# A change to a kernel

A Trainium2 kernel in raw Bass. Each change is traced through the code before it is run; then its result is given, and at the end why.

## The inputs

From the reference program:

~~~python
D_MODEL = 1024
BATCH = 1
SEQ = 512
DEPTH = 2
CHUNK = 64
Q_BLOCK = 128
N_MEM = 256
EPS = 1e-6
DA_HEADS = 4
DA_DIM = 64
DA_VDIM = 2 * DA_DIM
SB_HEADS = 4
SB_DIM = 64
MLA_HEADS = 4
MLA_NOPE = 64
MLA_ROPE = 32
MLA_V = 64
MLA_Q_RANK = 256
MLA_KV_RANK = 128
ROPE_THETA = 10000.0
NUM_BUCKETS = 32
MAX_DISTANCE = 128
MEM_HEADS = 4
MEM_DIM = 64
D_FF = 4 * D_MODEL
MIX_WIDTH = DA_HEADS * DA_VDIM + SB_HEADS * SB_DIM + MLA_HEADS * MLA_V
IN_SIZES = (DA_HEADS * 2 * DA_DIM, DA_HEADS * 2 * DA_DIM, DA_HEADS * DA_VDIM,
            SB_HEADS * SB_DIM, SB_HEADS * SB_DIM, SB_HEADS * SB_DIM,
            MLA_Q_RANK, MLA_KV_RANK, MLA_ROPE)
IN_COLS = sum(IN_SIZES)
HEAD_DIM = 64
N_MIXERS = 2
A_Q_HEADS = 16
A_KV_HEADS = 4
A_HALF_WINDOW = 128
B_GROUPS = ((128, 1), (512, 4), (2048, 16))
B_Q_HEADS = 8
B_KV_HEADS = 2
D_FF_2 = -(-8 * D_MODEL // (3 * 256)) * 256
A_QKV = (A_Q_HEADS + 2 * A_KV_HEADS) * HEAD_DIM
A_OUT = A_Q_HEADS * HEAD_DIM
N_B_LAYERS = DEPTH // 2
def setup_inputs(seed=0):
    out = dict(first_inputs(seed))
    for name, value in second_inputs(seed + 1).items():
        if name != "x":
            out[name + "_2"] = value
    return out
def setup_inputs(seed=0):
    import zlib
    import numpy as np
    out = dict(_drawn_inputs(seed))
    spreads = {}
    factors = {'mix_norm_g': 3.663,
     'da_q_norm_g': 8.0,
     'da_k_norm_g': 8.0,
     'da_subln_g': 8.0,
     'sb_out_g': 7.999,
     'mla_cq_norm_g': 8.0,
     'mla_ckv_norm_g': 6.316,
     'mla_q_norm_g': 8.0,
     'mla_k_norm_g': 8.0,
     'mla_out_g': 8.0,
     'memx_norm_g': 8.0,
     'mem_norm_g': 8.0,
     'mem_q_norm_g': 8.0,
     'mem_k_norm_g': 8.0,
     'ffn_norm_g': 3.57,
     'norm_mix_2': 6.577,
     'norm_ffn_2': 3.848,
     'a_sink_2': 8.0}
    for name, (base, spread) in spreads.items():
        noise = np.random.default_rng([zlib.crc32(name.encode()), seed]).standard_normal(out[name].shape)
        drawn = base * np.exp(spread * noise) if base else spread * noise
        out[name] = jnp.asarray(drawn.astype(out[name].dtype))
    for name, factor in factors.items():
        out[name] = (out[name] * factor).astype(out[name].dtype)
    return out
~~~

## The kernel

This version passes the check below. Parts that the changes do not touch are left out, as marked.

~~~python
import math
from contextlib import ExitStack
import numpy as np
import concourse.bass as bass
from concourse import mybir
F32 = mybir.dt.float32
F32R = mybir.dt.float32r
ACT = mybir.ActivationFunctionType
ALU = mybir.AluOpType
AX = mybir.AxisListType
P = 128
D = 1024
S = 512
KT = D // P
QT = S // P
LAYERS = 2
# ... lines 17 to 21 left out
HD = 64
# ... lines 23 to 44 left out
G_IN, G_UQ, G_OUT, G_MQ, G_MO, G_FF = 3, 25, 32, 40, 42, 50
# ... lines 46 to 49 left out
F_LAYER = F_MIX + 8 * FF_CHUNKS
# ... lines 51 to 62 left out
BANKS = 4
# ... lines 64 to 81 left out
(K_DAQ, K_DAK, K_SBO, K_MLAO, K_MEMQ, K_MEMK, K_SUBLN, K_CKV, K_CQ0, K_CQ1, K_MLAQ, K_MLAK,
 K_ROPEQ, K_ROPEK) = range(14)
KINDS = 12
# ... lines 85 to 175 left out
        self.g_tile = sem("g_tile")
        self.g_evac = sem("g_evac")
# ... lines 178 to 220 left out
class Mix:
    def __init__(self, sem):
# ... lines 223 to 228 left out
        self.sq = sem("mx_sq")
# ... lines 230 to 234 left out
        self.rope = sem("mx_rope")
# ... lines 236 to 291 left out
class Raw:
    def __init__(self, sem):
        self.hi = sem("raw_hi")
        self.lo = sem("raw_lo")
        self.sq = sem("raw_sq")
        self.sum = sem("raw_sum")
        self.rs = sem("raw_rs")
class HeadNorm:
    def __init__(self, sem, kind, turn):
        self.turn = turn
        self.sq = sem(kind + "_sq")
# ... lines 303 to 324 left out
def build(nc, t, out):
    with ExitStack() as ctx:
# ... lines 327 to 332 left out
        HF = nc.alloc_sbuf_tensor_at("HF", [P, 2 * KT, S], F32, offset=h_at)
# ... lines 334 to 337 left out
        PROJ = sb("PROJ", [P, 18, S])
# ... lines 339 to 351 left out
        PTS = sb("PTS", [P, 2, S])
# ... lines 353 to 363 left out
        PC = sb("PC", [P, KINDS + 2, LAYERS, 1])
# ... lines 365 to 373 left out
        PS = ctx.enter_context(nc.psum_tensor("PS", [P, 8, S], F32))
# ... lines 375 to 380 left out
        mix = Mix(sem)
# ... lines 382 to 392 left out
        sums_lhs = lambda x, whole: C[:, (C_WHOLE if whole else C_HALF) - 2 * x:(C_WHOLE if whole else C_HALF) - 2 * x + 32]
        q_nope, q_rope, k_rope = PROJ[:, 4:6, :], PROJ[:, 6, :], PROJ[:, 7, :]
        k_nope = ARENA[:, 0:1024].rearrange("p (t n) -> p t n", t=2)
        roots = lambda n: ARENA[:, 1024 + P * (n % 2):1024 + P * (n % 2) + P]
        eps_l = ARENA[:, 1536:1792].rearrange("p (t i c) -> p t i c", t=2, i=QT)
        cq_lo = ATTR[:, 1536:2560].rearrange("p (t n) -> p t n", t=2)
        sq_kv = RS[:, 1, :]
        sq_cq = SQ
        sq_ya = PTS[:, 0, :], PTS[:, 1, :], RS[:, 0, :], HF[:, 7, :]
        sq_ml = [PTS[:, 0, :], PTS[:, 1, :]] + [HF[:, 13, :], HF[:, 14, :], HF[:, 15, :], HF[:, 5, :]]
        kv_root = SM[:, 0:QT]
        def mem_half(L, lo, k):
            if L:
                return MEMTR[:, k, :] if lo else ATTR[:, N_MEM * k:N_MEM * k + N_MEM]
            return U[:, lo, k // 4, k // 2 % 2, 256 * (k % 2):256 * (k % 2) + 256]
        sq_memk = RS[:, 1, :].rearrange("p (j n) -> p j n", j=2)
        memk_root = RS[0:HD, 0, P:2 * P]
        mem_q = ARENA[:, 0:1024].rearrange("p (t n) -> p t n", t=2)
        sq_memq = RS
        end_sum = RS[:, 1, :]
        end_rs = SM[:, 0:QT]
        SU_X = 2 + MT + 1
        mem_root = ARENA[:, 1024:1024 + P]
        mem_rs = MB[:, 0:16].rearrange("p (i h) -> p i h", i=QT)
        mem_nm = lambda u: MB[:, 16 + 2 * (u % 2):18 + 2 * (u % 2)]
        mem_l = lambda u: MB[:, 20 + 2 * (u % 2):22 + 2 * (u % 2)]
        mem_rl = lambda u: MB[:, 24 + 2 * (u % 2):26 + 2 * (u % 2)]
        mem_p = lambda u, hh: ATT[:, 512 * (u % 2) + N_MEM * hh:512 * (u % 2) + N_MEM * hh + N_MEM]
        dav = VV[:, 0:2048].rearrange("p (i c) -> p i c", i=QT)
# ... lines 422 to 428 stand in the diff
        ml_lsum = lambda u, hh: SM[:, 8 + 2 * u + hh:9 + 2 * u + hh]
        ml_p = lambda u, hh: ATT[:, 1024 * (u % 2) + S * hh:1024 * (u % 2) + S * hh + S]
        ml_pt = lambda u, hh: (SQ if u % 2 else PTS)[:, hh, :]
        av = VV[:, 0:1024].rearrange("p (i c) -> p i c", i=QT)
        bv0 = VV[:, 0:512].rearrange("p (i c) -> p i c", i=QT)
        bv12 = VV[:, 512:1536].rearrange("p (i c) -> p i c", i=DIL)
        h32 = PS[:, BANKS:BANKS + 3, :]
        pa1 = PA[:, 0:64].rearrange("p (k l t o) -> p k l t o", k=4, l=LAYERS, o=1)
        G_MIX, G_MEMX, G_MEM, G_FFN = range(4)
        pa2 = PA[:, 64:96].rearrange("p (k l t) -> p k l t", k=2, l=2)
        pafin = PA[:, 96:104]
        ada_panel = lambda g: PROJ[:, 4 * g:4 * g + 4, :].rearrange("p a n -> p (a n)")
        ada_row = RS[:, 0, :]
        ada_rows = PTS[:, 0, 0:P]
        def ada_pair(h, k):
            return PROJ[:, 8 * (h % 2):8 * (h % 2) + 8, :].rearrange("p a n -> p (a n)").rearrange("p (g x) -> p g x", g=2)[:, :, 256 * k:256 * k + 256]
        def da_steps(u):
            return range(5 * u, 5 * u + 5) if u < 12 else range(60, 66) if u == 12 else range(10 * u - 64, 10 * u - 54)
        def da_dense(u):
            return [x // 8 if x < 64 else 4 + x // 16 for x in da_steps(u) if (x % 8 == 7 if x < 64 else x % 16 == 15)]
        squares = SQ[:, 0, :], SQ[:, 1, :], PTS[:, 0, :], PTS[:, 1, :]
        squares_all = squares + tuple(HF[:, i, :] for i in range(4))
        memf = MEMT[:, :, :].rearrange("p a n -> p (a n)")
        def by_residue(x):
            return x.rearrange("p (j a) -> p a j", a=DIL)
        mods = MOD[:, :].rearrange("p (l c) -> p l c", l=2)
        dbf = DB[:, :, :].rearrange("p a n -> p (a n)")
        nsl_a = C[:, C_SLA:C_SLA + A_Q].rearrange("p (h o) -> p h o", o=1)
        projf = PROJ[:, :, :].rearrange("p a n -> p (a n)")
# ... lines 458 to 654 left out
        def _(pool):
# ... lines 656 to 658 left out
            def split(at):
# ... lines 660 to 663 left out
                pool.tensor_scalar(WH[b][:, :], RAW[b][:, :], 1.0, 1.0, ALU.mult, ALU.mult).then_inc(s.split_hi, 1)
                pool.wait_ge(s.split_hi, at + 1)
                pool.tensor_tensor(WL[b][:, :], RAW[b][:, :], WH[b][:, :].bitcast(F32), ALU.subtract).then_inc(s.split_done, 1)
            def split_part(at, q, x):
                b, c = at % 2, slice(512 * q, 512 * q + 512)
                if q == 0:
                    pool.wait_ge(raw_ready[b], 16 * loads(at))
                    pool.wait_ge(s.panels_begun, at + 2)
                    apart(pool)
                pool.tensor_scalar(WH[b][:, c], RAW[b][:, c], 1.0, 1.0, ALU.mult, ALU.mult).then_inc(s.part_hi, 1)
                pool.wait_ge(s.part_hi, x + 1)
                pool.tensor_tensor(WL[b][:, c], RAW[b][:, c], WH[b][:, c].bitcast(F32), ALU.subtract).then_inc(s.part_lo, 1)
                if q == 3:
                    pool.sem_inc(s.split_hi, 1)
                    pool.wait_ge(s.part_lo, x + 1)
                    pool.sem_inc(s.split_done, 1)
            def memory_split(i):
                y, gain = MEMT[:, i, :], pa1[:, G_MEM, 1, i, :]
                pool.tensor_scalar(mem_half(1, 0, i), y, gain, 1.0, ALU.mult, ALU.mult).then_inc(s.m_hi, 1)
                pool.wait_ge(s.m_hi, KT + 2 * i + 1)
                pool.tensor_scalar(y, y, gain, 1.0, ALU.mult, ALU.mult).then_inc(s.m_hi, 1)
                pool.wait_ge(s.m_hi, KT + 2 * i + 2)
                pool.tensor_tensor(mem_half(1, 1, i), y, mem_half(1, 0, i).bitcast(F32), ALU.subtract).then_inc(s.m_lo, 1)
            for L in range(LAYERS):
                pb = L * PN_LAYER
                for n in range(PN_IN + 8):
                    split(pb + n)
                for n in range(PN_IN + 8, PN_OUT):
                    for q in range(4):
                        split_part(pb + n, q, 16 * L + 4 * (n - PN_IN - 8) + q)
# ... lines 694 to 699 stand in the diff
                for n in range(PN_OUT + 1, PN_LAYER):
                    split(pb + n)
                    i = (n - PN_FF) // 2 - 1
                    if L == 0 and (n - PN_FF) % 2 and 0 <= i < KT:
                        memory_split(i)
            for at in range(PN_A, PN_A + 2):
                split(at)
            pool.wait_ge(s.dist_in, 16)
            for h in range(A_Q):
                pool.tensor_scalar(win_bias(h), near, nsl_a[:, h, :], None, ALU.mult).then_inc(wa.bias, 1)
                if h in (1, 7):
                    split(PN_A + 2 + h // 7)
            pool.wait_ge(s.nsink, 1)
            for p in range(WIN_PAIRS + 1):
                if p < WIN_PAIRS:
                    if p >= 3:
                        pool.wait_ge(wa.pt, 2 * (p - 2))
                    pool.tensor_copy(win_sinks(p), NSINK[:, 2 * (p // QT):2 * (p // QT) + 2, :]).then_inc(wa.sink, 1)
                if p in win_parts:
                    x = win_parts.index(p)
                    split_part(PN_A + 4 + x // 4, x % 4, 16 * LAYERS + x)
            for at in range(PN_A + 9, PN_ALL):
                split(at)
        @block.tensor
        def _(pe):
            mm = pe.matmul
            def begin(at):
                pe.wait_ge(s.split_done, at + 3)
            def panel_t(b, at, tiles, g, bank0=0, n=S, tile_sem=None, evac=None, act=None, between=None):
# ... lines 729 to 805 left out
            def head_sums(a, count, q, last, width=lambda x: S, rows=P, whole=lambda x: False):
                for g in range(4):
                    pe.wait_ge(a.sq, count + 4 * q + g + 1)
# ... lines 809 to 909 left out
            for L in range(LAYERS):
# ... lines 911 to 1022 left out
                    ins.then_inc(da.pt, 1)
                def pv(u):
                    h, i = divmod(u, QT)
                    pe.wait_ge(da.pc, L * 16 + (u + 1))
                    if i == 0 and h:
                        pe.wait_ge(da.y, L * DA_HEADS + h)
                    for c in range(i + 1):
                        ins = mm(PS[:, 5, P * i:P * i + P], dav[:, c, h * P:h * P + P], PTS[:, u % 2, c * P:c * P + P],
                                 start=c == 0, stop=c == i)
                    if i == QT - 1:
                        ins.then_inc(da.o, 1)
                dense, n_units = dense_steps(), DA_HEADS * QT
                for u in range(n_units + 2):
                    steps = da_steps(u) if u < n_units else ()
                    if u < n_units:
                        scores(u)
                    for x in steps[:len(steps) // 2]:
                        next(dense)
                    if u >= 2:
                        pt(u - 2)
                    for x in steps[len(steps) // 2:]:
                        next(dense)
                    if u >= 2:
                        pv(u - 2)
                pe.drain().then_inc(s.left_pe, 1)
                enter(pe, st + 2)
                fb, tn, gu = L * F_LAYER, L * 5, gb + G_UQ
                emptied = lambda n: fb + BANKS + n + 1
                def feed(n):
                    pe.wait_ge(s.f_evac, fb + n + (4 if n == 22 else 3))
# ... lines 1053 to 1059 stand in the diff
                def token_spread(bank, n, row, wide=HD):
                    for c in range(QT):
                        for x in range(P // wide):
                            a = 32 * c + row + x
                            ins = mm(bank[wide * x:wide * x + wide, P * c:P * c + P], ident[:, a:a + 1].to_broadcast([P, wide]), roots(n),
                                     start=True, stop=True)
                    ins.then_inc(s.f_tile, 1)
                for c in range(QT):
                    ins = mm(PS[:, 5, c:c + 1], sq_kv[:, P * c:P * c + P], ones[:, 0:1], start=True, stop=True)
                ins.then_inc(mix.kv_ss, 1)
                b = (pb + PN_UQ) % 2
                begin(pb + PN_UQ)
                def up(n, ks, hi, lo, col):
                    bank = PS[:, n % BANKS, :]
                    pe.wait_ge(s.g_evac, gu + n + 1)
                    for k in range(ks):
                        c = slice(col + 384 * k, col + 384 * k + P)
                        ins = mm(bank, WL[b][:, c], hi(k), start=k == 0, stop=False)
                        if n == 0 and k == 0:
                            ins.then_inc(s.panels_begun, 1)
# ... lines 1080 to 1105 stand in the diff
                    for x, (hh, j) in enumerate(order):
                        r = slice(HD * hh, HD * hh + HD)
                        if x == 5:
                            pe.wait_ge(mix.z2, it + 1)
                        ins = mm(ZP(hh, j), PROJ[r, 10 + tp, P * j:P * j + P], PROJ[r, 8 + tp, P * j:S], start=x < 5, stop=False,
                                 skip_group_check=True)
                        if x == 0:
                            ins.then_inc(mix.z2, 1)
                    for hh, j in order:
                        ins = mm(ZP(hh, j)[:, 0:P], ident_r, sbneg_r, start=False, stop=False, skip_group_check=True)
                    ins.then_inc(mix.z, 1)
                def sb_rest(tp, hh):
                    it = L * 2 + tp
                    if hh == 0 and tp == 0:
                        keep_on(5, 10)
                    elif hh == 0:
                        pe.wait_ge(s.f_evac, fb + OUT_FEED[6] + 3)
                        keep_on(6 + OUT_FEED[6] % 2, 10)
                    pe.wait_ge(mix.sp, it * 8 + hh + 1)
                    for j in (0, 1, 3):
                        mm(ZP(hh, j), ntri, SP(hh, j), start=False, stop=j == QT - 1, skip_group_check=True)
                    if hh:
                        pe.wait_ge(mix.a, it * 2 + 1)
                    else:
                        pe.wait_ge(mix.sp, it * 8 + 2)
                    mm(ZP(hh, 2), ntri, SP(hh, 2), start=False, stop=False, skip_group_check=True)
                    mm(ZP(hh, 2)[:, P:2 * P], nones, SP(hh, 3), start=False, stop=True, skip_group_check=True)
                    for j in range(2):
                        mm(ZP(hh, j)[:, P:2 * P], nones, SP(hh, j + 1)[:, 0:P], start=False, stop=False, skip_group_check=True)
                    last, *both = sb_later(hh)
# ... lines 1136 to 1141 left out
                def sb_values(tp):
                    it = L * 2 + tp
                    pe.wait_ge(mix.a, it * 2 + 2)
                    if tp:
                        pe.wait_ge(mix.y, L * 4 + 1)
                    for j in range(QT):
                        for hh in range(2):
                            v0 = P * tp + HD * hh
                            ins = mm(PS[HD * hh:HD * hh + HD, 5, P * j:S], sbv[:, j, v0:v0 + HD], SP(hh, j), start=j == 0, stop=j == QT - 1)
                    ins.then_inc(mix.o, 1)
                def out_steps():
                    for i in range(KT):
# ... lines 1154 to 1157 left out
                        bank = feed(OUT_FEED[i])
# ... lines 1159 to 1173 left out
                pe.wait_ge(s.g_evac, gu + 7 + BANKS)
                pe.wait_ge(mix.rt, tn + TN_YA + 1)
                sb_scores(0)
                pe.wait_ge(mix.rope, L * 2 + 2)
                for x, y in enumerate((q_rope, k_rope)):
                    mm(feed(5 + x), ROT[:, :], y, start=True, stop=True).then_inc(s.f_tile, 1)
                quart = lambda x: C[:, C_QUART - 4 * x:C_QUART - 4 * x + 32]
                token_sums(TN_ML, 5, [(sums_lhs(0, False), sq_ml[0]), (sums_lhs(1, False), sq_ml[1]), (quart(0), sq_ml[2]),
                                      (quart(1), sq_ml[3]), (sums_lhs(2, False), sq_ml[4]), (sums_lhs(3, False), sq_ml[5]),
# ... lines 1183 to 1185 left out
                for x in range(4):
                    token_spread(feed(10 + x), TN_ML, 2 * x)
                for x in range(2):
                    token_spread(feed(14 + x), TN_ML, 4 * x, MLA_ROPE)
# ... lines 1190 to 1199 left out
                def scores(u):
# ... lines 1201 to 1207 left out
                    for hh in range(2):
                        r = slice(HD * hh, HD * hh + HD)
                        mm(ml_s(u, hh)[:, 0:n], q_nope[r, t, P * i:P * i + P], k_nope[r, t, 0:n], start=True, stop=False)
                    for hh in range(2):
                        r = slice(MLA_ROPE * (2 * t + hh), MLA_ROPE * (2 * t + hh) + MLA_ROPE)
                        mm(ml_s(u, hh)[:, 0:n], q_rope[r, P * i:P * i + P], k_rope[r, 0:n], start=False, stop=False)
# ... lines 1214 to 1225 left out
                def pv(u):
# ... lines 1227 to 1231 left out
                    for c in range(i + 1):
                        for hh in range(2):
                            v0 = P * t + HD * hh
                            ins = mm(PS[HD * hh:HD * hh + HD, 4 + t, P * i:P * i + P], mlv[:, c, v0:v0 + HD],
# ... lines 1236 to 1250 left out
                for u in range(2 * QT):
                    if u + 2 < 2 * QT:
                        scores(u + 2)
                    if u in (2, 3):
                        pe.wait_ge(mix.r, tn + TN_YB + 1)
                        token_spread(feed(19 + u), TN_YB, 2 * (u - 2))
# ... lines 1257 to 1283 left out
                token_spread(feed(23), TN_YC, 0)
# ... lines 1285 to 1290 left out
                token_spread(feed(24), TN_YC + 1, 0)
# ... lines 1292 to 1302 left out
                for k in range(KT):
# ... lines 1304 to 1313 left out
                    pe.wait_ge(raw.sq, L * 16 + k + 1)
# ... lines 1315 to 1417 left out
                for k in range(KT):
# ... lines 1419 to 1428 left out
                    pe.wait_ge(raw.sq, L * 16 + KT + k + 1)
# ... lines 1430 to 1786 left out
        def _(act):
# ... lines 1788 to 1795 left out
            def norm_root(b, sums=7):
                act.wait_ge(s.nsum, b + KT)
                f(RS[:, 0, 0:P], PS[:, sums, 0:P], ACT.Sqrt, scale=1.0 / D, bias=eps).then_inc(s.nrs, 1)
# ... lines 1799 to 1805 left out
            def norm_roots(b, tiles, src, width):
# ... lines 1807 to 1809 left out
                f(RS[:, 0, 0:P], PS[:, 7, 0:P], ACT.Sqrt, scale=1.0 / width, bias=eps).then_inc(s.nrs, 1)
# ... lines 1811 to 1827 left out
            def head_square(a, count, x, y, rows=slice(0, P)):
                if x >= 4:
                    act.wait_ge(a.ss, count // 4 + x // 4)
                f(squares[x % 4][rows, 0:y.shape[1]], y, ACT.Square).then_inc(a.sq, 1)
            def head_roots(a, stage, tiles, width=HD):
                act.wait_ge(a.ss, (stage + 1) * tiles // 4)
                at = 3 * (stage + a.turn)
                f(PS[:, 7, :], PS[:, 7, :], ACT.Sqrt, scale=1.0 / width, bias=eps).then_inc(s.hr, 1)
# ... lines 1836 to 1874 left out
            f(SM[:, SM_MR:SM_MR + MT], SM[:, SM_MS:SM_MS + MT], ACT.Sqrt, scale=1.0 / D, bias=eps).then_inc(s.su_act, 1)
            act.wait_ge(s.su_pc, 1)
            f(SM[:, SM_C:SM_C + KT], PA[:, 104:112], ACT.Silu)
            for i in range(KT):
                act.wait_ge(s.su_tr, i + 1)
                f(mem_half(0, 0, i), PS[:, i % BANKS, 0:N_MEM], ACT.Copy, scale=pa1[:, G_MEM, 0, i, :]).then_inc(s.m_hi, 1)
# ... lines 1881 to 1893 left out
            f(NSINK[:, :, :], SINK[:, :, :], ACT.Copy, scale=-1.0).then_inc(s.nsink, 1)
# ... lines 1895 to 1897 left out
            for L in range(LAYERS):
# ... lines 1899 to 1914 left out
                f(memk_root, PS[0:HD, 3, 0:P], ACT.Sqrt, scale=1.0 / HD, bias=eps[0:HD, :]).then_inc(me.k_rt, 1)
# ... lines 1916 to 1925 left out
                def take_dense(x):
                    bank = 6 + x % 2
                    if x < 2:
                        act.wait_ge(s.g_tile, g + 12 + x + 1)
                        f(sq_cq[:, x, :], PS[:, bank, :], ACT.Square)
                        f(PROJR[:, 12 + x, :], PS[:, bank, :], ACT.Copy, scale=PC[:, K_CQ0 + x, L, :]).then_inc(mix.cq_hi, 1)
# ... lines 1932 to 1936 left out
                    elif x in (4, 5):
                        act.wait_ge(s.g_tile, g + 12 + x + 1)
                        f(PROJ[:, 4 + x, :], PS[:, bank, :], ACT.Copy, scale=HD ** -0.5).then_inc(s.g_evac, 1)
# ... lines 1940 to 1944 left out
                for u in range(n_units + 2):
                    if u < n_units:
                        n = causal(u % QT)
                        y, z = ATT[:, S * (u % SLOTS):S * (u % SLOTS) + n], PS[:, 2 + u % 2, 0:n]
                        for m in range(2):
                            act.wait_ge(da.m, L * 32 + (2 * u + m + 1))
                            f(z if m else y, z if m else y, ACT.Exp, scale=-1.0, bias=nmx(u % 2, 2)[:, m:m + 1],
                              accum_out=lsum(u % 2, 2)[:, m:m + 1]).then_inc(da.e, 1)
                    if u >= 2:
                        n = causal((u - 2) % QT)
                        act.wait_ge(da.pt, L * 16 + (u - 1))
                        f(PTS[:, u % 2, 0:n], PS[:, 4, 0:n], ACT.Copy).then_inc(da.pc, 1)
                    for x in da_dense(u) if u < n_units else ():
                        take_dense(x)
                    if u >= 5 and u % QT == 1:
                        h = u // QT - 1
                        act.wait_ge(da.o, L * DA_HEADS + (h + 1))
                        f(PROJ[:, h, :], PS[:, 5, :], ACT.Copy).then_inc(da.y, 1)
                act.drain().then_inc(s.left_act, 1)
                root_next()
                enter(act, st + 2)
                fb, tn, gu = L * F_LAYER, L * 5, gb + G_UQ
                def square(dst, src):
                    f(dst, src, ACT.Square).then_inc(mix.sq, 1)
                def token_root(n, bank, scale, bias):
                    act.wait_ge(mix.ss, tn + n + 1)
                    f(roots(n), PS[:, bank, 0:P], ACT.Sqrt, scale=scale, bias=bias).then_inc(mix.rt, 1)
                def high(k):
                    act.wait_ge(mix.yn, L * KT + k + 1)
                    f(Hh[:, k, :], PS[:, fed_bank(Y_FEED[k]), :], ACT.Copy).then_inc(mix.yh, 1)
                def taken(n, dst, square_to=None, scale=1.0):
                    bank = PS[:, n % BANKS, :]
                    act.wait_ge(s.g_tile, gu + n + 1)
                    if square_to is not None:
                        square(square_to, bank)
                    return f(dst, bank if len(dst.shape) == 2 else bank.rearrange("p (i c) -> p i c", i=dst.shape[1]), ACT.Copy, scale=scale)
                for x in range(4):
                    square(sq_ya[x], PROJ[:, x, :])
# ... lines 1983 to 2005 stand in the diff
                    act.wait_ge(mix.z, it + 1)
                    if tp:
                        act.wait_ge(mix.o, it)
                    for hh in range(2):
                        f(sb_head(ATT, hh), sb_head(psf, hh), ACT.Abs).then_inc(mix.x, 1)
                    if tp == 0:
                        token_root(TN_ML, 5, 1.0 / MLA_DIM, C[:, C_MLB:C_MLB + 1])
                    for hh in range(2):
                        act.wait_ge(mix.x, it * 6 + hh + 1)
                        f(sb_head(ATT, hh), sb_head(ATT, hh), ACT.Exp, scale=-1.0).then_inc(mix.x, 1)
                    for hh in range(2):
                        act.wait_ge(mix.x, it * 6 + 2 + hh + 1)
                        f(sb_head(ATT, hh), sb_head(ATT, hh), ACT.Ln, bias=1.0).then_inc(mix.x, 1)
                def stick_weights(tp):
                    it = L * 2 + tp
                    for hh in range(2):
                        act.wait_ge(mix.rs, it * 2 + hh + 1)
                        f(sb_head(ATT, hh), sb_head(psf, hh), ACT.Exp).then_inc(mix.a, 1)
                def stick_out(tp):
                    act.wait_ge(mix.o, L * 2 + tp + 1)
                    square(RS[:, tp, :], PS[:, 5, :])
                    f(PROJ[:, 8 + tp, :], PS[:, 5, :], ACT.Copy).then_inc(mix.y, 1)
                stick(0)
                stick_weights(0)
                stick(1)
                stick_out(0)
                stick_weights(1)
                stick_out(1)
                token_root(TN_YB, 5, 1.0 / HD, eps)
                for u in range(-1, 2 * QT):
# ... lines 2036 to 2047 left out
                    if u in (2, 3):
                        high(2 + u)
                    if u == QT + 1:
                        act.wait_ge(mix.po, L * 2 + 1)
                        square(RS[:, 0, :], PS[:, 4, :])
# ... lines 2053 to 2056 left out
                square(RS[:, 1, :], PS[:, 5, :])
                f(PROJ[:, 13, :], PS[:, 5, :], ACT.Copy).then_inc(mix.y, 1)
                high(6)
                token_root(TN_YC + 1, 5, 1.0 / HD, C[:, C_YCB:C_YCB + 1])
                high(7)
                def raw_high(n, g, dst, gain):
                    for i in range(KT):
                        act.wait_ge(s.g_evac, BANKS + g + i + 1)
                        f(dst[:, i, :], X[:, i, :], ACT.Copy, scale=pa1[:, gain, L, i, :]).then_inc(raw.hi, 1)
                        if i >= 4:
                            act.wait_ge(raw.sum, n + i - 3)
                        f(squares[i % 4], X[:, i, :], ACT.Square).then_inc(raw.sq, 1)
                raw_high(L * 16, gb + G_OUT, PROJR, G_MEMX)
                act.wait_ge(s.g_tile, gb + G_MQ + 1)
                f(mem_q[:, 0, :], PS[:, 0, :], ACT.Copy, scale=PC[:, K_MEMQ, L, :]).then_inc(me.q0, 1)
# ... lines 2072 to 2075 left out
                f(mem_root, PS[:, 2, 0:P], ACT.Sqrt, scale=1.0 / HD, bias=C[:, C_MLB:C_MLB + 1]).then_inc(me.rt, 1)
# ... lines 2077 to 2080 left out
                for u in range(2 * QT + 1):
                    if u < 2 * QT:
                        tp, i = divmod(u, QT)
                        for hh in range(2):
                            act.wait_ge(me.nm, L * 8 + u + 1)
                            f(mem_p(u, hh), PS[:, 4 + 2 * (u % 2) + hh, 0:N_MEM], ACT.Exp, scale=mem_rs[:, i, 2 * tp + hh:2 * tp + hh + 1],
# ... lines 2087 to 2096 left out
                f(RS[:, 0, 0:P], PS[:, 7, 0:P], ACT.Sqrt, scale=1.0 / D, bias=eps).then_inc(s.nrs, 1)
# ... lines 2098 to 2132 left out
            def query(T, bank):
                act.wait_ge(s.g_tile, G_A + 4 + T + 1)
                f(PROJ[:, T, :], PS[:, bank, :], ACT.Copy, scale=HD ** -0.5).then_inc(s.g_evac, 1)
            for T in range(2):
                query(T, T)
            for p in range(WIN_PAIRS + 4):
# ... lines 2139 to 2142 left out
                if p < WIN_PAIRS:
                    act.wait_ge(wa.sink, p + 1)
                    k0, k1 = window(p % QT)
                    for hh in range(2):
                        act.wait_ge(wa.m, 2 * p + hh + 1)
                        y = win_p(p, hh)[:, 0:1 + P * (k1 - k0)]
                        f(y, y, ACT.Exp, scale=-1.0, bias=dil_nmx(p, hh), accum_out=dil_lsum(p, hh)).then_inc(wa.e, 1)
# ... lines 2150 to 2178 left out
            def query(T, bank):
                act.wait_ge(s.g_tile, G_B + T + 1)
                o = DIL_TILES[T] % (B_Q // 2)
                f(PROJ[:, DIL_TILES[T], :], PS[:, bank, :], ACT.Copy, scale=C[:, C_SLB + o:C_SLB + o + 1]).then_inc(s.g_evac, 1)
            for T in range(4, 8):
                query(T, T % BANKS)
            for p in range(DIL_PAIRS + 4):
# ... lines 2186 to 2193 left out
                if p < DIL_PAIRS:
                    for hh in range(2):
                        act.wait_ge(di.m, 2 * p + hh + 1)
                        y = dil_p(p, hh)
                        f(y, y, ACT.Exp, scale=-1.0, bias=dil_nmx(p, hh), accum_out=dil_lsum(p, hh)).then_inc(di.e, 1)
# ... lines 2199 to 2213 left out
            for i in range(KT):
# ... lines 2215 to 2218 left out
                f(PROJ[:, i, :], X[:, i, :], ACT.Copy, scale=pafin[:, i:i + 1]).then_inc(s.nh, 1)
            act.wait_ge(s.nsum, 48 + KT + 1)
            f(end_rs, PS[:, 7, 0:QT], ACT.Sqrt, scale=1.0 / D, bias=eps).then_inc(s.nrs, 1)
            act.wait_ge(s.nbc, 9)
            act.wait_ge(s.nrinv, 9)
            for i in range(QT):
                f(projf[:, 4096 + D * i:4096 + D * i + S], PS[:, i, :], ACT.Copy, scale=end_rs[:, i:i + 1]).then_inc(s.nhi, 1)
        @block.vector
        def _(dve):
# ... lines 2228 to 2231 left out
            def norm(b, n, tiles, src, gain, dst=0, shift=None, order=lambda x: x):
                v.wait_ge(s.nbc, n + 1)
                for i in range(tiles + 1):
                    if i < tiles:
                        if i >= 3:
                            v.wait_ge(s.nlo, b + (i - 2))
                        v.scalar_tensor_tensor(h32[:, i % 3, :], src(i), gain(i), PS[:, 7, :], ALU.mult, ALU.mult).then_inc(s.nh, 1)
# ... lines 2239 to 2246 left out
            def residual(tile, bank, tile_sem, evac, at, gate=1.0):
                v.wait_ge(tile_sem, at + 1)
                v.scalar_tensor_tensor(X[:, tile, :], PS[:, bank, :], gate, X[:, tile, :], ALU.mult, ALU.add).then_inc(evac, 1)
# ... lines 2250 to 2252 left out
            def softmax_units(a, base, n, width):
                for u in range(n + 1):
# ... lines 2255 to 2261 left out
                    if u < n:
                        v.wait_ge(a.m, at + 1)
                        v.tensor_scalar(nmx(b), mx(b), -1.0, None, ALU.mult).then_inc(a.nm, 1)
                    if u >= 1:
                        y = slot(u - 1, width(u - 1))
                        v.wait_ge(a.r, at)
                        v.tensor_scalar(y, y, rsum(o), None, ALU.mult).then_inc(a.dg, 1)
# ... lines 2269 to 2280 left out
            def pair_norms(a, stage, tiles, src, gain, bank=lambda x: x):
                roots_inverse(a, stage)
                for x in range(tiles):
                    y = src(x)
                    v.wait_ge(a.bc, stage * tiles + (x + 1))
                    v.scalar_tensor_tensor(y, y, gain(x), PS[0:y.shape[0], bank(x), 0:y.shape[1]], ALU.mult, ALU.mult).then_inc(a.qk, 1)
# ... lines 2287 to 2296 left out
            for i in range(MT):
                row = projf[:, 4096 + i * D:4096 + (i + 1) * D]
                v.tensor_scalar(row, row, SM[:, SM_MS + i:SM_MS + i + 1], None, ALU.mult).then_inc(s.su_ri, 1)
# ... lines 2300 to 2302 left out
            for i in range(KT):
                v.wait_ge(s.m_hi, i + 1)
                v.scalar_tensor_tensor(mem_half(0, 1, i), PS[:, i % BANKS, 0:N_MEM], pa1[:, G_MEM, 0, i, :], mem_half(0, 0, i).bitcast(F32),
                                       ALU.mult, ALU.subtract).then_inc(s.m_lo, 1)
# ... lines 2307 to 2314 left out
            v.tensor_tensor(prod, lp[:, :, 0, :], lp[:, :, 1, :], ALU.mult).then_inc(s.su_lam, 1)
# ... lines 2316 to 2319 left out
            v.tensor_copy(PC[:, 0:K_MLAQ, :, :], kinds[:, 0:K_MLAQ, :, :]).then_inc(s.su_mod, 1)
            for half in range(2):
                v.tensor_copy(PC[HD * half:HD * half + HD, K_MLAQ:KINDS, :, :], kinds[0:HD, K_MLAQ:KINDS, :, :]).then_inc(s.su_mod, 1)
            for h in range(MLA_HEADS):
                r = slice(MLA_ROPE * h, MLA_ROPE * h + MLA_ROPE)
                v.tensor_copy(PC[r, K_ROPEQ:K_ROPEK + 1, :, :], kinds[HD:MLA_DIM, K_MLAQ:KINDS, :, :]).then_inc(s.su_mod, 1)
            v.tensor_copy(MOD[:, :], PS[:, 7, 112:208]).then_inc(s.su_mod, 1)
            v.wait_ge(s.su_mod, 8)
            for k, l, by in ([(k, l, HD ** -0.5) for k in (K_DAQ, K_MEMQ) for l in range(LAYERS)]
                             + [(k, l, MLA_DIM ** -0.5) for k in (K_MLAQ, K_ROPEQ) for l in range(LAYERS)]
                             + [(K_SUBLN, l, 1.0 - LAM_INIT[l]) for l in range(LAYERS)]):
                v.tensor_scalar(PC[:, k, l, :], PC[:, k, l, :], by, None, ALU.mult)
# ... lines 2332 to 2336 left out
            for L in range(LAYERS):
# ... lines 2338 to 2344 left out
                for j in range(2):
                    y = MEMK[:, j, :]
                    v.scalar_tensor_tensor(y, y, PC[:, K_MEMK, L, :], PS[:, 7, 256 * j:256 * j + 256], ALU.mult, ALU.mult).then_inc(me.k, 1)
# ... lines 2348 to 2352 left out
                pair_norms(da, L, 8, lambda x: PROJ[:, x, :], lambda x: PC[:, K_DAK if x >= 4 else K_DAQ, L, :], lambda x: 4 + x % 4)
                n_units = DA_HEADS * QT
                for u in range(n_units + 1):
# ... lines 2356 to 2362 left out
                    if u >= 1:
# ... lines 2364 to 2367 left out
                        v.reciprocal(rsum(o, 2), lsum(o, 2)).then_inc(da.r, 1)
                        v.wait_ge(da.r, at + 1)
                        v.tensor_scalar(r1, r1, NLAM[:, L, :], None, ALU.mult).then_inc(da.r, 1)
                        v.tensor_scalar(y, y, r0, None, ALU.mult).then_inc(da.r, 1)
                        v.wait_ge(da.r, at + 3)
                        v.scalar_tensor_tensor(y, z, r1, y, ALU.mult, ALU.add).then_inc(da.dg, 1)
                    for x in da_dense(u) if u < n_units else ():
                        if x < 2:
                            v.wait_ge(mix.cq_hi, L * 2 + x + 1)
                            v.scalar_tensor_tensor(cq_lo[:, x, :], PS[:, 6 + x % 2, :], PC[:, K_CQ0 + x, L, :], PROJR[:, 12 + x, :].bitcast(F32),
                                                   ALU.mult, ALU.subtract).then_inc(s.g_evac, 1)
                v.drain().then_inc(s.left_dve, 1)
                enter(v, st + 2)
                fb, tn, gu = L * F_LAYER, L * 5, gb + G_UQ
                fed = lambda n: PS[:, fed_bank(n), :]
                def token_inverse(n):
                    v.wait_ge(mix.rt, tn + n + 1)
                    v.reciprocal(roots(n), roots(n)).then_inc(mix.r, 1)
                def normed(k):
                    kind = K_SUBLN if k < 4 else K_SBO if k < 6 else K_MLAO
                    v.wait_ge(s.f_tile, fb + Y_FEED[k] + 1)
                    v.scalar_tensor_tensor(fed(Y_FEED[k]), PROJ[:, Y_TILE[k], :], PC[:, kind, L, :], fed(Y_FEED[k]),
                                           ALU.mult, ALU.mult).then_inc(mix.yn, 1)
                def low(k):
                    v.wait_ge(mix.yh, L * KT + k + 1)
                    v.tensor_tensor(Hl[:, k, :], fed(Y_FEED[k]), Hh[:, k, :].bitcast(F32), ALU.subtract).then_inc(s.f_evac, 1)
                def out(i):
                    residual(i, 6 + OUT_FEED[i] % 2, s.f_tile, s.f_evac, fb + OUT_FEED[i])
                v.wait_ge(mix.kv_rt, L + 1)
                v.reciprocal(kv_root, kv_root).then_inc(mix.kv_r, 1)
# ... lines 2398 to 2409 stand in the diff
                    v.wait_ge(s.f_tile, fb + n + 1)
                    v.tensor_tensor(fed(n), fed(n), sin, ALU.mult).then_inc(mix.sin, 1)
                    v.wait_ge(mix.sin, L * 2 + x + 1)
                    v.wait_ge(mix.cos, L * 2 + x + 1)
                    v.tensor_tensor(y, y, fed(n), ALU.add).then_inc(s.f_evac, 1)
                token_inverse(TN_ML)
                for i in range(3):
                    out(i)
                for x in range(4):
                    n = 10 + x
                    y = k_nope[:, x - 2, :] if x >= 2 else q_nope[:, x, :]
                    v.wait_ge(s.f_tile, fb + n + 1)
                    v.scalar_tensor_tensor(y, y, PC[:, K_MLAK if x >= 2 else K_MLAQ, L, :], fed(n), ALU.mult, ALU.mult).then_inc(s.f_evac, 1)
                for x, y in enumerate((q_rope, k_rope)):
                    n = 14 + x
                    v.wait_ge(s.f_tile, fb + n + 1)
                    v.tensor_tensor(y, y, fed(n), ALU.mult).then_inc(s.f_evac, 1)
                psf = PS[:, :, :].rearrange("p a n -> p (a n)")
                def softplus(tp):
                    it = L * 2 + tp
                    for hh in range(2):
                        v.wait_ge(mix.x, it * 6 + 4 + hh + 1)
                        y = sb_head(ATT, hh)
                        v.scalar_tensor_tensor(y, sb_head(psf, hh), 0.0, y, ALU.max, ALU.add).then_inc(mix.sp, 1)
                    for hh in range(2):
                        last, *both = sb_later(hh)
                        if hh == 0:
                            v.wait_ge(mix.sp, it * 8 + 2)
                        v.tensor_tensor(last, SP(hh, 2)[:, P:2 * P], SP(hh, 3), ALU.add).then_inc(mix.sp, 1)
                        v.tensor_tensor(both[0], SP(hh, 1)[:, P:2 * P], SP(hh, 2)[:, 0:P], ALU.add).then_inc(mix.sp, 1)
# ... lines 2440 to 2446 left out
                def sums_squared(t):
                    l = SM[:, 8 + 8 * t:16 + 8 * t].rearrange("p (i c) -> p i c", i=QT)
                    v.wait_ge(mix.e, L * 16 + 8 * t + 8)
                    v.scalar_tensor_tensor(eps_l[:, t, :, 0:2], l, HD * EPS, l, ALU.mult, ALU.mult).then_inc(mix.pl, 1)
# ... lines 2451 to 2459 left out
                for u in range(2 * QT):
                    if u + 2 < 2 * QT:
                        greatest_logits(u + 2)
                    if u in (2, 3):
                        normed(2 + u)
# ... lines 2465 to 2467 left out
                    if u in (2, 3):
                        low(2 + u)
# ... lines 2470 to 2473 left out
                normed(6)
                low(6)
                token_inverse(TN_YC + 1)
                normed(7)
                low(7)
                def raw_low(i, n, dst, hi, gain):
                    v.wait_ge(raw.hi, n + i + 1)
                    v.scalar_tensor_tensor(dst, X[:, i, :], pa1[:, gain, L, i, :], hi.bitcast(F32), ALU.mult, ALU.subtract).then_inc(raw.lo, 1)
# ... lines 2482 to 2487 left out
                v.tensor_scalar(mem_q[:, 1, :], PS[:, 1, :], PC[:, K_MEMQ, L, :], None, ALU.mult).then_inc(me.q1, 1)
# ... lines 2489 to 2494 left out
                def greatest(u):
# ... lines 2496 to 2500 left out
                    v.tensor_tensor(mem_nm(u), mem_nm(u), mem_rs[:, i, 2 * t:2 * t + 2], ALU.mult).then_inc(me.nm, 1)
                greatest(0)
                greatest(1)
                for u in range(2 * QT):
# ... lines 2505 to 2507 left out
                    for hh in range(2):
                        y = mem_p(u, hh)
                        v.tensor_scalar(y, y, mem_rl(u)[:, hh:hh + 1], None, ALU.mult).then_inc(me.dg, 1)
# ... lines 2511 to 2523 left out
                def lo(c, e):
                    for j in range(2):
                        v.wait_ge(s.g_tile, gb + c * 2 + (G_FF + j + 1))
                        v.scalar_tensor_tensor(SQ[:, j, :], PS[:, 2 * e + j, :], 0.0, RS[:, 1, :], ALU.max, ALU.mult).then_inc(s.g_evac, 1)
# ... lines 2528 to 2530 left out
                def ada(h):
# ... lines 2532 to 2535 left out
                    for k in range(KT):
                        by = SM[:, SM_C + k:SM_C + k + 1]
                        if k:
                            v.wait_ge(s.ada_sum, KT * (L * ADA_HALVES + h) + k)
                            to = acc if k < KT - 1 else ada_row.rearrange("p (g x) -> p g x", g=2)
                            v.scalar_tensor_tensor(to, ada_pair(h, k), by, acc, ALU.mult, ALU.add).then_inc(s.ada_sum, 1)
                        else:
                            v.tensor_scalar(acc, ada_pair(h, k), by, None, ALU.mult).then_inc(s.ada_sum, 1)
                lo(0, 0)
                for c in range(FF_CHUNKS):
# ... lines 2546 to 2557 left out
                    if c - 2 == ADA_HALVES:
# ... lines 2559 to 2565 left out
                        v.scalar_tensor_tensor(GN2[:, L, :, :], total.rearrange("p (k x) -> p k x", k=2)[:, :, 8:16], 1.0, pa2[:, :, L, :],
                                               ALU.add, ALU.mult).then_inc(s.ada_add, 1)
# ... lines 2568 to 2570 left out
            def swiglu(g0, f0, u0, gate, also=None):
                def hidden(c, e):
                    for j in range(2):
                        v.wait_ge(s.r32, c * 2 + (u0 - 64 + j + 1))
                        v.wait_ge(s.g_tile, c * 4 + (g0 + 2 + j + 1))
                        v.tensor_tensor(PS[:, 2 + j, :], SQ[:, j, :], PS[:, 2 + j, :], ALU.mult).then_inc(s.u_in, 1)
# ... lines 2577 to 2593 left out
            for p in range(WIN_PAIRS + 4):
                T = (p - 7) // QT
                if p >= 7 and p % QT == 3:
                    v.wait_ge(wa.o, T + 1)
                    v.wait_ge(wa.pc[0], win_copied(QT * T + QT - 1))
                    v.tensor_tensor(PS[:, 5, :], PS[:, 5, :], dil_spread, ALU.mult).then_inc(wa.n, 1)
# ... lines 2600 to 2636 left out
            def dil_residual(i, bank, at):
                v.wait_ge(s.g_tile, at + 1)
                x = X[:, i, :].rearrange("p (j a) -> p j a", a=DIL)
                v.scalar_tensor_tensor(x, PS[:, bank, :].rearrange("p (a j) -> p j a", a=DIL), MOD[:, 64 + i:65 + i], x,
                                       ALU.mult, ALU.add).then_inc(s.g_evac, 1)
            for p in range(DIL_PAIRS + 4):
                o = (p - 7) // DIL
                if p >= 7 and p % DIL == 3:
                    v.wait_ge(di.o, o + 1)
                    v.wait_ge(di.act_pc, dil_copied(DIL * o + 3, 3)[0])
                    v.tensor_tensor(PS[:, 5, :], PS[:, 5, :], dil_spread, ALU.mult).then_inc(di.n, 1)
# ... lines 2648 to 2686 left out
            for i in range(QT):
                v.wait_ge(s.f_tile, F_END + i + 1)
                v.tensor_scalar(projf[:, 4096 + D * i + S:4096 + D * i + D], PS[:, 4 + i, :], end_rs[:, i:i + 1], None, ALU.mult).then_inc(s.f_evac, 1)
# ... lines 2690 to 2709 left out
~~~

## The check

Each version is built for the chip and then run in the instruction-level simulator with its race detector on. The run must end, and the outputs must be finite and agree with the reference within bounds. A version can fail by a data race, a semaphore race, a deadlock, NaN or inf, wrong values, a read of memory that it has not written, or a refusal by the build. The simulator fills memory that was never written with NaN and refuses most reads of bytes that still belong to an earlier tile.

## Change 1, to the kernel above

~~~diff
--- before.py
+++ after.py
@@ -422,7 +422,7 @@
         sbv = VV[:, 2048:3072].rearrange("p (i c) -> p i c", i=QT)
         mlv = ARENA[:, 3072:4096].rearrange("p (i c) -> p i c", i=QT)
         TN_YA, TN_ML, TN_YB, TN_YC = range(4)
-        TN_SQ = (0, 4, 10, 12, 13, 14)
+        TN_SQ = (0, 4, 9, 11, 12, 13)
         fed_bank = lambda n: 5 if n in (21, 22) else 6 + n % 2
         ml_s = lambda u, hh: PS[:, 2 * (u % 2) + hh, :]
         ml_nmx = lambda u, hh: SM[:, 2 * (u % 2) + hh:2 * (u % 2) + hh + 1]
@@ -694,6 +694,8 @@
                 split(pb + PN_OUT)
                 pool.wait_ge(mix.kv_ss, L + 1)
                 pool.memset(eps_l, 0.0)
+                pool.tensor_tensor(sq_ml[3], PROJ[:, 15, :], PROJ[:, 15, :], ALU.mult).then_inc(mix.rope, 1)
+                pool.tensor_scalar(k_rope, PROJ[:, 15, :], PC[:, K_ROPEK, L, :], 1.0, ALU.mult, ALU.mult).then_inc(mix.rope, 1)
                 for x, y in enumerate((q_rope, k_rope)):
                     pool.wait_ge(s.f_tile, L * F_LAYER + 5 + x + 1)
                     pool.tensor_tensor(y, y, cos, ALU.mult).then_inc(mix.cos, 1)
@@ -1053,7 +1055,7 @@
                     return PS[:, fed_bank(n), :]
                 def token_sums(n, bank, parts, more=False):
                     for x, (sel, sq) in enumerate(parts):
-                        pe.wait_ge(mix.sq, L * 14 + TN_SQ[n] + min(x + 1, TN_SQ[n + 1] - TN_SQ[n]))
+                        pe.wait_ge(mix.sq, L * 13 + TN_SQ[n] + min(x + 1, TN_SQ[n + 1] - TN_SQ[n]))
                         for c in range(QT):
                             ins = mm(PS[32 * c:32 * c + 32, bank, 0:P], sel, sq[:, P * c:P * c + P], start=x == 0, stop=x == len(parts) - 1 and not more)
                     return ins
@@ -1080,26 +1082,30 @@
                         mm(bank, WH[b][:, c], lo(k), start=False, stop=False)
                         ins = mm(bank, WH[b][:, c], hi(k), start=False, stop=k == ks - 1)
                     ins.then_inc(s.g_tile, 1)
-                for x in range(3):
+                def up_query(x):
                     up(x, 2, lambda k: PROJR[:, 12 + k, :], lambda k: cq_lo[:, k, :], P * x)
+                up_query(0)
+                up_query(1)
                 token_sums(TN_YA, 4, [(sums_lhs(x, True), sq_ya[x]) for x in range(4)]).then_inc(mix.ss, 1)
                 pe.wait_ge(mix.kv_r, L + 1)
                 bank = feed(0)
                 for c in range(QT):
                     ins = mm(bank[:, P * c:P * c + P], kv_root[:, c:c + 1].to_broadcast([P, P]), ident, start=True, stop=True)
                 ins.then_inc(s.f_tile, 1)
+                up_query(2)
                 pe.wait_ge(mix.r, tn + TN_YA + 1)
                 for x in range(2):
                     token_spread(feed(1 + x), TN_YA, 2 * x, P)
                 pe.wait_ge(s.f_evac, emptied(0))
                 for tp in range(2):
                     up(3 + tp, 1, lambda k: Hh[:, 4, :], lambda k: Hl[:, 4, :], 768 + P * tp)
+                token_spread(feed(3), TN_YA, 4, P)
                 for j in range(2):
-                    token_spread(feed(3 + j), TN_YA, 4 + 2 * j, P)
-                    pe.wait_ge(s.g_evac, gu + 5 + j + 1)
+                    pe.wait_ge(s.g_evac, gu + BANKS)
                     fill_s((5 + j) % BANKS, (2 * j, 2 * j + 1), 256, [0],
                            lambda W, k: W[b][:, 1024:1280],
                            lambda k: 4, plain_tokens, False)
+                token_spread(feed(4), TN_YA, 6, P)
                 def sb_scores(tp):
                     it = L * 2 + tp
                     order = (0, 2), (1, 0), (0, 0), (1, 1), (0, 1), (1, 2), (0, 3), (1, 3)
@@ -1983,23 +1989,19 @@
                 act.wait_ge(mix.kv_ss, L + 1)
                 f(kv_root, PS[:, 5, 0:QT], ACT.Sqrt, scale=1.0 / P, bias=eps).then_inc(mix.kv_rt, 1)
                 token_root(TN_YA, 4, 1.0 / HD, eps)
-                for tp in range(2):
-                    taken(tp, q_nope[:, tp, :], sq_ml[tp]).then_inc(s.g_evac, 1)
+                taken(0, q_nope[:, 0, :], sq_ml[0]).then_inc(s.g_evac, 1)
+                taken(1, q_nope[:, 1, :], sq_ml[1]).then_inc(s.g_evac, 1)
                 act.wait_ge(mix.kv_n, L + 1)
                 f(Hh[:, 4, :], PS[:, 6, :], ACT.Copy).then_inc(mix.kv_hi, 1)
-                high(0)
                 act.wait_ge(s.g_tile, gu + 3)
                 square(sq_ml[2], PS[:, 2, :])
                 f(q_rope, PS[:, 2, :], ACT.Copy, scale=PC[:, K_ROPEQ, L, :]).then_inc(s.g_evac, 1)
+                high(0)
                 high(1)
                 for tp in range(2):
                     taken(3 + tp, k_nope[:, tp, :], sq_ml[4 + tp]).then_inc(s.g_evac, 1)
                 high(2)
-                taken(5, mlv[:, 0:2, :]).then_inc(s.g_evac, 1)
-                square(sq_ml[3], PROJ[:, 15, :])
-                f(k_rope, PROJ[:, 15, :], ACT.Copy, scale=PC[:, K_ROPEK, L, :]).then_inc(mix.rope, 2)
                 high(3)
-                taken(6, mlv[:, 2:4, :]).then_inc(s.g_evac, 1)
                 psf = PS[:, :, :].rearrange("p a n -> p (a n)")
                 def stick(tp):
                     it = L * 2 + tp
@@ -2398,12 +2400,18 @@
                 token_inverse(TN_YA)
                 v.wait_ge(s.f_tile, fb + 1)
                 v.scalar_tensor_tensor(fed(0), PROJ[:, 14, :], PC[:, K_CKV, L, :], fed(0), ALU.mult, ALU.mult).then_inc(mix.kv_n, 1)
-                normed(0)
                 v.wait_ge(mix.kv_hi, L + 1)
                 v.tensor_tensor(Hl[:, 4, :], fed(0), Hh[:, 4, :].bitcast(F32), ALU.subtract).then_inc(s.f_evac, 1)
-                for k in range(1, 4):
-                    normed(k)
-                    low(k - 1)
+                normed(0)
+                normed(1)
+                low(0)
+                low(1)
+                normed(2)
+                for j in range(2):
+                    v.wait_ge(s.g_tile, gu + 5 + j + 1)
+                    v.tensor_copy(mlv[:, 2 * j:2 * j + 2, :], PS[:, (5 + j) % BANKS, :].rearrange("p (i c) -> p i c", i=2)).then_inc(s.g_evac, 1)
+                low(2)
+                normed(3)
                 low(3)
                 for x, y in enumerate((q_rope, k_rope)):
                     n = 5 + x
~~~

### Trace

1. The hunks in order:
   - `TN_SQ` becomes (0, 4, 9, 11, 12, 13).
   - Pool gains a square of `PROJ[:, 15, :]` into `sq_ml[3]` (HF 14) and a scaled copy into `k_rope` (PROJ 7), each adding 1 to `mix.rope`.
   - The `token_sums` stride goes from 14 to 13.
   - On PE, `up_query(2)` moves behind feed 0, feed 3's spread stays before both `fill_s` calls and feed 4's moves after them, and the `g_evac` wait drops to `gu + BANKS`.
   - On ACT, `high(0)` moves behind the `q_rope` copy, and the k_rope work and both `mlv` copies go.
   - On DVE, the low/normed order changes and the two `mlv` copies arrive from banks 1 and 2, each adding 1 to `g_evac`.

2. Count of `mix.sq`. ACT squares per layer are now `sq_ya` 4, `sq_ml` 0, 1, 2, 4, 5 (5), `stick_out` 2, RS 0 and RS 1, so 13. The boundaries 0, 4, 9, 11, 12, 13 match.
   In the ML sums the parts wait with min(x+1, 5): x=0→1 (sq_ml0), x=1→2, x=2→3 (sq_ml2), x=3→4, x=4→5 (ACT's fifth is sq_ml5, its fourth sq_ml4), x=5→5. ACT issues 0, 1, 2, 4, 5, so every ACT square is counted in time. Part x=3 reads `sq_ml[3]`, now Pool's. PE runs `pe.wait_ge(mix.rope, L * 2 + 2)` before the rotations, which stand before `token_sums(TN_ML, ...)`, and 2 is reached only when both Pool instructions are complete. Covered.

3. Pool's new operands. All are SBUF: HF, PROJ, PC. The pointer scalar with `1.0, ALU.mult, ALU.mult` has the same form as `memory_split`. `K_ROPEK` is 13 and PC has KINDS + 2 = 14 kinds, so the index is in range. PC was filled by DVE at set-up.
   Are the old bytes free and PROJ 15 written? Pool waits for `mix.kv_ss`, which PE raises after `pe.drain()` and `enter(pe, st + 2)`. The matmul readers of PROJ 7 are therefore done. The body of `enter` and the evacuation of PROJ 15 are left out; ACT and DVE raise `left_act` and `left_dve` after drains at the same stage boundary. HF 14 is next written as Hl 6 by `low(6)` (if Hl is the upper half of HF; that line is left out), long after the ML sums.

4. Does a Pool read follow another core's write? The square and the copy are partition-wise and independent. The later `pool.tensor_tensor(y, y, cos, ...)` on `k_rope` waits for `f_tile` of feed 6, which PE raises after waiting on `mix.rope`. That wait orders the read-modify-write too.

5. The weak spot: `pe.wait_ge(s.g_evac, gu + BANKS)`. Evacuation of tile k brings the counter to gu + BANKS + k + 1, so the old waits, gu+6 and gu+7, meant tiles 1 and 2, the last occupants of banks 1 and 2. The new value means no tile of this group. What then keeps `fill_s` off bank 1 and bank 2 while ACT reads them?
   PE first runs `token_spread(feed(3), ...)`. `feed(3)` waits for `f_evac` ≥ fb+6. With `emptied(0)` = fb+5, that is feed 1 emptied, raised by `low(0)`. `low(0)` waits for `mix.yh`, raised by `high(0)`. On ACT `high(0)` now stands after `taken(0)`, `taken(1)`, the square of bank 2 and the `q_rope` copy. The Trainium skill on PSUM states that the ScalarE queue is strict FIFO, and `taken` already signals only on its copy while its square reads the same bank. Tiles 1 and 2 are read before `high(0)` completes, so banks 1 and 2 are free on both trips. The moved `high(0)` closes the removed wait.

6. Could `f_evac` reach fb+6 by another increment? DVE's order is the kv low (fb+5), `low(0)` (fb+6), `low(1)` (fb+7), `low(2)`, `low(3)`. All come from one engine, so the count keeps its meaning.

7. Could `g_evac` now be met by the wrong engine? ACT raises tiles 0 to 4 and DVE tiles 5 and 6. `up(3)` needs gu+4 and `up(4)` needs gu+5 (tile 0). DVE's copies need `g_tile` gu+6 and gu+7, raised by fills that follow `up(4)` on PE, so DVE cannot feed those waits. The loop's gu+4 is already met. The next PE wait, gu+7+BANKS, needs all seven increments whatever their order.

8. Deadlock walk.
   - PE: up0, up1, YA sums (`mix.ss`), kv_r, feed 0, up2, `mix.r`, feed 1, feed 2 (needs fb+5).
   - ACT: YA root after ss, tiles 0 and 1, `kv_hi` after `kv_n`. DVE: YA inverse, kv norm after f_tile 1, kv low → fb+5. None of these needs feed 2.
   - DVE `normed(0)` needs feed 1 and `normed(1)` feed 2. ACT needs tile 2, from up2, already issued, then `high(0)` and `high(1)`. DVE runs `low(0)` and `low(1)`.
   - PE up3, up4, feed 3 after `low(0)`, fills 5 and 6, feed 4 after `low(1)` (fb+7).
   - DVE `normed(2)` after feed 3, copies after the fills, `low(2)` after `high(2)`, which follows ACT's tiles 3 and 4; then `normed(3)` after feed 4.
   No edge points backwards. Pool reaches its work from `kv_ss`, raised before all of this; its `split(pb + PN_OUT)` wait is unseen, but up(0) has begun its panel by then.

9. Fed banks 6 and 7. Feed 0 is in bank 6, 1 in 7, 2 in 6, 3 in 7, 4 in 6. DVE now finishes the kv low before `normed(0)`. `normed(1)` writes bank 6 while `high(0)` reads bank 7; `normed(2)` writes bank 7 after `low(0)` and feed 3; `high(1)` finishes with bank 6 before `low(1)`, which precedes feed 4. No bank is shared without order.

10. `mlv` on DVE. `PS[:, 1, :]` and `PS[:, 2, :]` become [P, 2, 256], matching `mlv[:, 2j:2j+2, :]`; each tensor_copy has one PSUM input, which is allowed. Readers in the MLA `pv` follow PE's wait on gu+7+BANKS. The next writers of banks 1 and 2, `sb_scores`, follow it too.

11. `sq_ml[0]` shares PTS 0 with `sq_ya[0]`. ACT's `token_root(TN_YA, ...)` waits for `mix.ss` before `taken(0)`, and the YA sums still raise it after their last read. Moving up2 leaves that intact.

12. Weighing. The riskiest new access is `fill_s` overwriting banks 1 and 2 behind a nearly empty wait; the chain ACT FIFO → `high(0)` → `low(0)` → `feed(3)` orders it. The counts, banks and waits agree. What remains uncertain is in left-out lines such as `enter` and `fill_s`. The forecast is a pass.

Verdict before the run: it passes the check (chance of passing: 83 in 100).

### Result

The version passed the check. It also gave the right result on a Trainium2 chip.

## Why change 1 passed

A near version failed with a data race:

~~~text
RaceCondition: Single-core race (core 0)
WRITE(PTS) without proper synchronization with prior op READ(PTS) which is PE instruction #1022, but this WRITE is only synchronized with PE instructions through #1015.
Prior Instruction I-3252 :  PE Matmult wait:S[mx_sq]>=1 out=[dt.float32@PS_set+2048:[[4096, 32], [1, 128]]] in=[dt.float32@PTS_set:[[1024, 128], [1, 128]], dt.float32@C_set+963:[[1141, 128], [1, 32]]] start_tensor_calc=True stop_tensor_calc=False tile_size=(128, 32) tile_position=(0, 0) 
[cut]
~~~

From that version to this one:

~~~diff
--- before.py
+++ after.py
@@ -1102,5 +1102,5 @@
                 token_spread(feed(3), TN_YA, 4, P)
                 for j in range(2):
-                    pe.wait_ge(s.g_evac, gu + 6 + 2 * j)
+                    pe.wait_ge(s.g_evac, gu + BANKS)
                     fill_s((5 + j) % BANKS, (2 * j, 2 * j + 1), 256, [0],
                            lambda W, k: W[b][:, 1024:1280],
@@ -1989,6 +1989,6 @@
                 act.wait_ge(mix.kv_ss, L + 1)
                 f(kv_root, PS[:, 5, 0:QT], ACT.Sqrt, scale=1.0 / P, bias=eps).then_inc(mix.kv_rt, 1)
+                token_root(TN_YA, 4, 1.0 / HD, eps)
                 taken(0, q_nope[:, 0, :], sq_ml[0]).then_inc(s.g_evac, 1)
-                token_root(TN_YA, 4, 1.0 / HD, eps)
                 taken(1, q_nope[:, 1, :], sq_ml[1]).then_inc(s.g_evac, 1)
                 act.wait_ge(mix.kv_n, L + 1)
~~~

The code puts two uses on one buffer: `sq_ya[0]` and `sq_ml[0]` are both `PTS[:, 0, :]`. PE's YA sums read it, then ACT's `taken(0, q_nope[:, 0, :], sq_ml[0])` squares into it.

This version runs `token_root(TN_YA, 4, 1.0 / HD, eps)` first, and that helper holds `act.wait_ge(mix.ss, tn + n + 1)`. PE raises `mix.ss` on the last YA sum, so the read is over before the write.

The near version issues `taken(0, ...)` before `token_root`. Its own wait, `s.g_tile` at `gu + 1`, covers only `up(0)`. PE then runs `up(1)`, which is six matmuls (two `ks`, three each), and then the sums. That fits the message: the write is synchronized through #1015, and the read is #1022, seven later. The message shows `wait:S[mx_sq]>=1`, PTS as input and PSUM offset 2048, which is bank 4, so it is the first YA sum. The part of the message shown does not name the write; among the lines that differ, only the square of `taken(0)` writes PTS.

The other edit, to `pe.wait_ge(s.g_evac, gu + BANKS)`, is not this race. Banks 1 and 2 stay safe there because `feed(3)` waits for `low(0)`, which follows `high(0)`, which ACT now issues after reading both banks.

The rule, that this write needs a wait covering PE's earlier read, comes from the message.

The trace in hindsight. The forecast was right. Step 11 decided it: it named the shared PTS 0 and the `mix.ss` wait that the near version places after the write, although step 12 ranked the `fill_s` overwrite as riskier. The counts hold: 13 squares per layer, `feed(3)` at fb+6, and gu+11 for all seven tiles. Steps 5, 6, 8 and 9 rest on `Y_FEED`, which is left out; step 3 rests on `enter`, on the evacuation of PROJ 15 and on a guess about `Hl`. The pass settles those doubts for the simulator, and the chip run gave the right result.

To carry over. When evacuations are reordered on one engine, check each scratch buffer that two names share: the wait proving the old reader finished may sit in a neighbouring helper, such as `token_root`, and must still precede the first new write.
